# A change to a kernel

A Trainium2 kernel in Tile. Each change is traced through the code before it is run; then its result is given, and at the end why.

## The inputs

From the reference program:

~~~python
D_MODEL = 1024
BATCH = 1
SEQ = 512
DEPTH = 2
HY_WIDTH = D_MODEL // 4
HY_GROUPS = 4
ATT_WIDTH = D_MODEL // 2
ATT_HEADS = 4
ATT_HEAD_DIM = ATT_WIDTH // (2 * ATT_HEADS)
POOL_WINDOWS = (2, 4, 8, 16)
POOL_WIDTH = D_MODEL - HY_WIDTH - ATT_WIDTH
POOL_GROUP = POOL_WIDTH // len(POOL_WINDOWS)
IN_WIDTH = 3 * HY_WIDTH + 3 * ATT_WIDTH + POOL_WIDTH
ROPE_THETA = 500000.0
ROPE_DIM = ATT_HEAD_DIM // 4
Q_BLOCK = 128
HY_EMB = 33
HY_BANDS = (HY_EMB - 1) // 2
HY_FILTER_HIDDEN = 64
HY_DECAY_TARGET = 1e-2
HY_FAST_DECAY = 0.3
HY_SLOW_DECAY = 1.5
HY_SHIFT = 0.0
N_GROUPS = 4
EXPERTS_PER_GROUP = 4
N_EXPERTS = N_GROUPS * EXPERTS_PER_GROUP
TOP_K_IN_GROUP = 2
D_EXPERT = 256
PLE_DIM = 256
LN_EPS = 1e-5
RMS_EPS = 1e-5
DN_ALPHA = (2 * DEPTH) ** 0.25
DN_BETA = (8 * DEPTH) ** -0.25
kernel_name = 'hybrid_hyena_diffattn_pool_hmoe_encoder'
~~~

The reference program's inputs, by name, type and shape:

~~~text
x: float32 [1, 512, 1024]
p: float32 [2, 1, 512, 256]
ln0_g: float32 [1024]
ln0_b: float32 [1024]
w_in: float32 [2, 1024, 2560]
hy_conv_w: float32 [2, 3, 768]
hy_conv_b: float32 [2, 768]
hy_fw1: float32 [2, 33, 64]
hy_fb1: float32 [2, 64]
hy_freq1: float32 [2, 64]
hy_fw2: float32 [2, 64, 64]
hy_fb2: float32 [2, 64]
hy_freq2: float32 [2, 64]
hy_fw3: float32 [2, 64, 512]
hy_bias: float32 [2, 256]
att_lq1: float32 [2, 64]
att_lk1: float32 [2, 64]
att_lq2: float32 [2, 64]
att_lk2: float32 [2, 64]
att_subln_g: float32 [2, 128]
pool_w: float32 [2, 4, 64, 64]
pool_b: float32 [2, 4, 64]
pool_scale: float32 [2, 256]
w_out: float32 [2, 1024, 1024]
ln1_g: float32 [2, 1024]
ln1_b: float32 [2, 1024]
moe_wgc: float32 [2, 1024, 4]
moe_bgc: float32 [2, 4]
moe_wgf: float32 [2, 1024, 16]
moe_bgf: float32 [2, 16]
moe_w1: float32 [2, 16, 1024, 256]
moe_w3: float32 [2, 16, 1024, 256]
moe_w2: float32 [2, 16, 256, 1024]
ple_wg: float32 [2, 1024, 1024]
ple_bg: float32 [2, 1024]
ple_wp: float32 [2, 256, 1024]
ln2_g: float32 [2, 1024]
ln2_b: float32 [2, 1024]
~~~

## The kernel

This version passes the check below. Parts that the changes do not touch are left out, as marked.

~~~python
import contextlib
import math
import numpy as np
import concourse.bass as bass
import concourse.tile as tile
from concourse import mybir
F32 = mybir.dt.float32
F32R = mybir.dt.float32r
BF16 = mybir.dt.bfloat16
I32 = mybir.dt.int32
AF = mybir.ActivationFunctionType
OP = mybir.AluOpType
AX = mybir.AxisListType
PSUM = bass.MemoryType.PSUM
DRAM = bass.MemoryType.DRAM
D = 1024
S = 512
NT = 4
DEPTH = 2
IN_W = 2560
NE = 16
NL = 2
ALPHA = (2 * DEPTH) ** 0.25
LN_EPS = 1e-5
RMS_EPS = 1e-5
MAGIC = 12582912.0
TWO_PI_HI = 6.28125
TWO_PI_LO = 2.0 * math.pi - 6.28125
C_ID = 0
C_TRI = 128
C_ALT = 256
C_COS = 520
C_SIN = 584
C_DESC = 648
C_PINV = 652
C_PW = 684
C_ROW = 686
C_IOTA = 690
C_N = 818
VEC = [
# ... lines 41 to 43 left out
VOFF = {}
# ... lines 45 to 48 left out
NVEC = _o
def two_parts(t):
    def cut(x):
        m, e = np.frexp(x)
        return np.ldexp(np.round(m * 2048), e - 11)
    hi = cut(t)
    return np.stack([hi, cut(t - hi)], 1).astype(np.float32)
def constants():
    f4 = np.float32
# ... lines 58 to 71 left out
    for ct in range(2):
        for half in range(2):
            w = 2 << (2 * ct + half)
            pos = np.concatenate([np.arange(8), np.arange(S - 8, S)])
            lo = np.clip(pos - w // 2, 0, S - 1)
            hi = np.clip(pos + w // 2 - 1, 0, S - 1)
            c[half * 64:half * 64 + 64, C_PINV + ct * 16:C_PINV + ct * 16 + 16] = 1.0 / (hi - lo + 1)
            c[half * 64:half * 64 + 64, C_PW + ct] = 1.0 / w
    c[:, C_ROW:C_ROW + 4] = np.arange(4) * 128 + np.arange(128)[:, None] - S
    c[:, C_IOTA:C_IOTA + 128] = np.arange(128)
# ... lines 82 to 92 left out
    q = np.arange(256)[:, None].astype(np.int64)
    ti = np.zeros((2, 512, 258), np.float64)
    ti[0, :256] = np.cos(th * ((2 * q * m) % 1024))
    ti[0, 256:] = np.sin(th * (((2 * q + 1) * m) % 1024))
    ti[1, :256] = np.sin(th * ((2 * q * m) % 1024))
    ti[1, 256:] = np.cos(th * (((2 * q + 1) * m) % 1024))
    ti[1, :, 256:] = 0.0
    ti[0, :, 257:] = 0.0
    out["tabi"] = two_parts(ti)
    t = np.linspace(0.0, 1.0, S, dtype=f4)[:, None]
    wpos = (f4(2.0 * math.pi) * np.arange(S, dtype=f4)[:, None] / f4(S)).astype(f4)
    bands = np.linspace(1e-4, 15, 16, dtype=f4)[None, :]
    a = (wpos * bands).astype(f4).astype(np.float64)
    z = np.concatenate([t, np.cos(a).astype(f4), -np.sin(a).astype(f4)], -1)
    zp = np.concatenate([z, np.zeros((1, 33), f4)], 0)
    order = np.concatenate([np.arange(0, 257), [512], np.arange(511, 255, -1), [512, 512]])
    out["zt"] = np.ascontiguousarray(zp[order].T.astype(f4))
    deltas = np.linspace(math.log(1e-2) / 1.5, math.log(1e-2) / 0.3, 256, dtype=f4)[None, :]
    win = np.exp((-t * np.abs(deltas)).astype(f4).astype(np.float64)).astype(f4)
    winp = np.concatenate([win, np.zeros((1, 256), f4)], 0)
    i = np.arange(256)
    w4 = np.stack([np.concatenate([winp[i], winp[i + 1]], -1),
                   np.concatenate([winp[511 - i], winp[512 - i]], -1)])
    out["win"] = np.ascontiguousarray(w4.astype(f4))
    return out
SLOT = 1056
HALF = 544
def _view(t, shape):
    if len(shape) == 2:
        return t
    letters = "abcdef"[:len(shape) - 1]
    return t.rearrange(f"p ({' '.join(letters)}) -> p {' '.join(letters)}", **dict(zip(letters, shape[1:])))
def flat(t):
    n = len(t.shape) - 1
    if n == 1:
        return t
    letters = " ".join("abcdef"[:n])
    return t.rearrange(f"p {letters} -> p ({letters})")
class Trunk:
    NSLOT = 33
    NHALF = 7
    FSTEPS = (0, 7), (1, 5), (3, 5), (3, 8)
    P_A = 5, 3
    H = [[4.0, 2, 0, 1], [1.5, 5.5, 1, 1.5]]
    W = [
        [[3, 3.0, 4.0, 1.0, 4, 0, 1, 3],
         [2, 5.5, 1.5, 0.5, 4.0, 1.5, 0, 0],
         [5.5, 3.5, 2.0, 2, 1.0, 3.0, 0.5, 2],
         [3, 3.5, 1.5, 0.5, 6.0, 3.0, 0, 1.0]],
        [[3, 5, 2.5, 0, 3, 1.5, 0, 0],
         [3.0, 3.5, 0, 0, 3.5, 4, 2.0, 0],
         [4.5, 4.0, 0, 1.5, 6.5, 3.0, 0.5, 0.5],
         [3.5, 3, 1, 1.5, 3, 1.0, 2.5, 2]],
    ]
    N = [[5.5, 2.0, 1.5, 2], [5.5, 0, 3.5, 3.5]]
    R = [[3.0, 9.0], [6.0, 7.0]]
    W6 = [[2, 4, 1.5], [2, 2, 0.5]]
    E_END = 10
    PLE_AT = 3, 12
    P_LAST = 8, 4
    P_END = 7, 3
    P_LN = 14, 1
    P_MOE = 14, 3
    APART = [[], [0, 1, 3]]
    ZPE = [[1], [1, 2, 3]]
    def __init__(self, ctx, tc, A, C, out, dbg=None):
        self.ctx, self.tc, self.nc = ctx, tc, tc.nc
        self.A, self.C, self.out, self.dbg = A, C, out, dbg or {}
        pool = lambda name, bufs=1, **kw: ctx.enter_context(tc.tile_pool(name=name, bufs=bufs, **kw))
        self.cp = pool("const")
        self.pp = pool("ps", 8, space=PSUM)
        self.big = pool("big", 2)
        self.slots = pool("slots")
        self.xp = pool("xe", 2)
        self.sm = pool("small", 2)
        self.dp = pool("dram", space=DRAM)
        self.units, self.pos, self.nraw, self.nsplit = [], 0, 0, 0
        self.raws, self.parts, self.pwp, self.kxs, self.sums = {}, {}, {}, {}, {}
        self.ahead_raw, self.ahead_split, self.cap = 4, 2, 1 << 30
        self.cur, self.credit, self.stop, self.fresh, self.last = None, 0.0, 0, False, None
    def s4(self, shape, name, dt=F32):
        n = int(np.prod(shape[1:]))
        return _view(self.slots.tile([128, n], dt, name=name, tag="s4", bufs=self.NSLOT,
                                     padded_shape=[128, SLOT]), shape)
    def s2(self, shape, name, dt=F32):
        n = int(np.prod(shape[1:]))
        return _view(self.slots.tile([128, n], dt, name=name, tag="s2", bufs=self.NHALF,
                                     padded_shape=[128, HALF * 4 // mybir.dt.size(dt)]), shape)
    def ps(self, name):
        return self.pp.tile([128, 512], F32, name=name, tag="bank")
    def dump(self, name, ap):
        if name in self.dbg:
            self.nc.gpsimd.dma_start(self.dbg[name], ap)
    def mm3(self, ps, a, b, start, stop):
        mm = self.nc.tensor.matmul
        mm(ps, a[0], b[0], start=start, stop=False)
        mm(ps, a[0], b[1], start=False, stop=False)
        mm(ps, a[1], b[0], start=False, stop=stop)
    def split(self, hi, lo, src):
        self.nc.scalar.copy(hi, src)
        self.nc.vector.tensor_sub(lo, src, hi.bitcast(F32))
    def add(self, srcs, shape, emit):
        self.units.append((srcs, shape, emit))
    def pump(self, upto_raw, upto_split):
        nc = self.nc
        upto_raw = min(upto_raw, len(self.units) - 1, self.cap)
        while self.nraw <= upto_raw:
            srcs, shape, _ = self.units[self.nraw]
            raw = self.s4([128] + shape, "raw")
            for view, src in srcs:
                nc.sync.dma_start(view(raw), src)
            self.raws[self.nraw] = raw
            self.nraw += 1
        while self.nsplit <= min(upto_split, self.nraw - 1):
            _, shape, _ = self.units[self.nsplit]
            raw = self.raws.pop(self.nsplit)
            hi, lo = self.s4([128] + shape, "whi", F32R), self.s4([128] + shape, "wlo", F32R)
            with self.behind():
                self.split(flat(hi), flat(lo), flat(raw))
            self.parts[self.nsplit] = (hi, lo)
            self.nsplit += 1
    def fill(self, n=1):
        for _ in range(n):
            while self.pos < len(self.units) and not self.work(None):
                pass
        self.credit = 0.0
    def fill_us(self, us):
        self.credit += us
        while self.credit > 0 and self.pos < self.stop:
            self.work(1)
    def work(self, pieces):
        p = self.pos
        if self.cur is None:
            self.pump(p, p)
            self.cur = self.units[p][2](self.parts.pop(p))
            self.fresh = True
        done = 0
        for us in self.cur:
            done += 1
            self.credit -= us
            if self.fresh and us:
                self.fresh = False
                self.pump(p + self.ahead_raw, p + self.ahead_split)
            if done == pieces:
# ... lines 237 to 240 left out
    def row_bcast(self, src, n):
        return bass.AP(tensor=src.tensor, offset=src.offset, ap=[[0, 128], [1, n]])
    def gain(self, g, b):
        out = []
        for src in (g, b):
            t = self.s4([128, 1024], "gain")
            self.nc.sync.dma_start(t, self.row_bcast(src, 1024))
            out.append(t)
        return out
    def rsqrt(self, out, x, scale, eps, n):
        nc = self.nc
        xh = self.sm.tile([128, n], F32, name="rs_x", tag=f"rsx{n}")
# ... lines 253 to 256 left out
        half = self.sm.tile([128, n], I32, name="rs_h", tag=f"rsh{n}")
        nc.vector.tensor_scalar(half, xh.bitcast(I32), 1, None, op0=OP.logical_shift_right)
        y = self.sm.tile([128, n], I32, name="rs_y", tag=f"rsy{n}")
        nc.vector.tensor_scalar(y, half, -1.0, 1597463007.0 + 1073741824.0 - 4194304.0, op0=OP.mult, op1=OP.add)
        y = y.bitcast(F32)
        t = self.sm.tile([128, n], F32, name="rs_t", tag=f"rst{n}")
# ... lines 263 to 270 left out
    def behind(self):
        return self.tc.issue_after(self.last) if self.last is not None else contextlib.nullcontext()
    def ln_stats(self, x):
        nc = self.nc
        rs = self.sm.tile([128, 1], F32, name="lnrs0", bufs=4)
        if self.last is None:
            st = self.sm.tile([128, 2, 6], F32, name="bnst")
            nc.vector.bn_stats(st[:, 0], x[:, 0:512])
            nc.vector.bn_stats(st[:, 1], x[:, 512:1024])
            mv = self.sm.tile([128, 2], F32, name="bnmv")
# ... lines 281 to 286 left out
    def ln(self, x, y, gb, sums, halves=False, eps=LN_EPS):
        nc = self.nc
        mean = sums[0]
        nc.vector.scalar_tensor_tensor(y, x, mean, gb[0], op0=OP.subtract, op1=OP.mult)
        if len(sums) == 3:
            rs = self.sm.tile([128, 1], F32, name="lnrs")
            self.rsqrt(rs, sums[1], sums[2], eps, 1)
        else:
            rs = sums[1]
        for cs in (slice(0, 512), slice(512, 1024)) if halves else (slice(0, 1024),):
            self.last = nc.vector.scalar_tensor_tensor(y[:, cs], y[:, cs], rs, gb[1][:, cs], op0=OP.mult,
                                                       op1=OP.add).ins
    def ln_tile(self, t, eps, apart):
        h, sums = self.h[t], self.sums.pop(t)
        if not apart:
            return self.ln(h, h, self.gb, sums, eps=eps)
        nc = self.nc
        ps = [self.ps("ln") for _ in range(2)]
        cs = [slice(c * 512, (c + 1) * 512) for c in range(2)]
        for c in range(2):
            nc.vector.scalar_tensor_tensor(ps[c], h[:, cs[c]], sums[0], self.gb[0][:, cs[c]], op0=OP.subtract, op1=OP.mult)
        rs = self.sm.tile([128, 1], F32, name="lnrs")
        self.rsqrt(rs, sums[1], sums[2], eps, 1)
        for c in range(2):
            self.last = nc.vector.scalar_tensor_tensor(h[:, cs[c]], ps[c], rs, self.gb[1][:, cs[c]], op0=OP.mult,
                                                       op1=OP.add).ins
    def moments(self, x, sums=None):
        nc = self.nc
        if sums is None:
            sums = self.sm.tile([128, 2], F32, name="lnsum", bufs=4)
            for c in range(2):
                nc.scalar.activation(self.s2([128, 512], "lnsq", BF16), x[:, c * 512:(c + 1) * 512], AF.Copy,
                                     accum_out=sums[:, c:c + 1])
        mean = self.sm.tile([128, 1], F32, name="lnmean", bufs=4)
        neg = self.sm.tile([128, 1], F32, name="lnneg", bufs=4)
        nc.vector.tensor_scalar(neg, sums[:, 0:1], sums[:, 1:2], -1.0 / 1024, op0=OP.add, op1=OP.mult)
        var = self.sm.tile([128, 1], F32, name="lnvar", bufs=4)
        nc.scalar.activation(self.s2([128, 1024], "lnsq", BF16), x, AF.Square, bias=neg, accum_out=var)
        nc.vector.tensor_scalar(mean, neg, -1.0, None, op0=OP.mult)
        return mean, var, 1.0 / 1024
    def transpose_hl(self, src, hi, lo):
        nc = self.nc
        for half in range(2):
            ps = self.ps("tr")
            for k in range(4):
                c = (half * 4 + k) * 128
                nc.tensor.transpose(ps[:, k * 128:(k + 1) * 128], src[:, c:c + 128], self.ident)
            ks = slice(half * 4, half * 4 + 4)
            self.split(hi[:, ks], lo[:, ks], ps.rearrange("p (k n) -> p k n", k=4))
    def stream_tile(self, h, hT, t):
        ts = slice(t * 128, (t + 1) * 128)
        self.transpose_hl(h, hT[0][:, :, ts], hT[1][:, :, ts])
    def new_hT(self):
        return [self.big.tile([128, 8, 512], F32R, name=f"hT{x}", tag="big") for x in range(2)]
    def setup(self):
        nc, A = self.nc, self.A
        cst = self.cst
        self.ident = cst[:, C_ID:C_ID + 128]
        self.alt = cst[:, C_ALT:C_ALT + 258]
        self.cos = cst[:, C_COS:C_COS + 64].rearrange("p (t d) -> p t d", t=NT)
        self.sin = cst[:, C_SIN:C_SIN + 64].rearrange("p (t d) -> p t d", t=NT)
        self.iota = cst[:, C_IOTA:C_IOTA + 128]
        self.ones = self.cp.tile([128, 128], F32, name="ones")
        nc.vector.memset(self.ones, 1.0)
        self.tri_b = self.cp.tile([128, 128], BF16, name="tri_b")
        nc.vector.tensor_copy(self.tri_b, cst[:, C_TRI:C_TRI + 128])
        self.ones_b = self.cp.tile([128, 128], BF16, name="ones_b")
        nc.vector.memset(self.ones_b, 1.0)
    def setup_late(self):
        nc, A = self.nc, self.A
        vr = self.s2([128, 128], "vr")
        for name, rows in VEC:
            src = A[name]
            nc.sync.dma_start(vr[VOFF[name]:VOFF[name] + rows],
                              bass.AP(tensor=src.tensor, offset=src.offset, ap=[[128, rows], [1, 128]]))
        ps = self.ps("vps")
        nc.tensor.transpose(ps[:, :NVEC], vr[:NVEC], self.ident[:NVEC, :NVEC])
        self.vec = self.cp.tile([128, NVEC], F32, name="vec")
        nc.vector.tensor_copy(self.vec, ps[:, :NVEC])
        self.pw = self.cp.tile([128, DEPTH * 2, 128], F32, name="pw")
        nc.vector.memset(self.pw, 0.0)
        for half in range(2):
            src = A["pool_w"]
            nc.sync.dma_start(
                self.pw[half * 64:half * 64 + 64, :, half * 64:half * 64 + 64],
                bass.AP(tensor=src.tensor, offset=src.offset + half * 4096,
                        ap=[[64, 64], [2 * 4096, DEPTH * 2], [1, 64]]))
        for _ in range(2):
            x = self.xp.tile([128, 1024], F32, name="xe", tag="xe")
            nc.vector.memset(x, 0.0)
    def lam(self):
        nc, A = self.nc, self.A
# ... lines 379 to 385 left out
        s = self.sm.tile([128, 2, 2], F32, name="lam_s")
        nc.vector.tensor_reduce(s, lq[:, :, :, 0], axis=AX.X, op=OP.add)
        nc.scalar.activation(s, s, AF.Exp)
        self.nlam = self.cp.tile([128, DEPTH], F32, name="nlam")
# ... lines 390 to 393 left out
    def lam_init(i):
        return 0.8 - 0.6 * math.exp(-0.3 * i)
    def v(self, name, row):
        o = VOFF[name] + row
        return self.vec[:, o:o + 1]
    def filter_hidden(self):
        nc, A = self.nc, self.A
        NP = 516
# ... lines 402 to 413 left out
        for step in (1, 2):
            fr, fb = self.v(f"hy_freq{step}", 0), self.v(f"hy_fb{step}", 0)
            bias = self.sm.tile([128, 1], F32, name="fbias")
            nc.vector.tensor_mul(bias, fr, fb)
            arg = self.hdn
            for h in range(2):
                ps = self.ps("fh")
                hs = slice(h * (NP // 2), (h + 1) * (NP // 2))
                nc.tensor.matmul(ps[:, :NP // 2], w[:k], x[:k, hs], start=True, stop=True)
                if step == 2 and h == 0:
                    arg = self.s2([128, NP], "farg")
                nc.scalar.activation(arg[:, hs], ps[:, :NP // 2], AF.Identity, scale=fr, bias=bias)
# ... lines 426 to 434 left out
    def table(self, name, b, shape):
        out = []
        for x in range(2):
            t = self.s4(shape, name, F32R)
            self.nc.gpsimd.dma_start(t, self.C[name][b, x].rearrange("(n p) f -> p n f", p=128))
            out.append(t)
        return out
    def load_forward(self):
        self.tabf = []
        for b in range(2):
            self.tabf.append(self.table("tabf", b, [128, 2, 512]))
    def load_inverse(self):
        self.tabi = []
        for b in range(2):
            self.tabi.append(self.table("tabi", b, [128, 4, 258]))
    def filters(self, i):
        nc = self.nc
        fold = []
        for nt in range(2):
            fb = []
            for s in range(2):
# ... lines 456 to 458 left out
                base = nt * 128 + s * 258
                lo, hi = i * 64, i * 64 + 64
                for part, off in ((0, base), (1, base + (1 - 2 * s))):
                    nc.tensor.matmul(ps[:, part * 256:(part + 1) * 256], self.hdn[lo:hi, off:off + 128],
                                     self.fw3[lo:hi, part * 256:(part + 1) * 256], start=True, stop=True)
                nc.vector.tensor_mul(w, ps, w)
                fb.append(w)
# ... lines 466 to 478 left out
        for ct in range(2):
            cs = slice(ct * 128, ct * 128 + 128)
            sq = self.sm.tile([128, 2], F32, name="ksum")
            ed = self.sm.tile([128, 2], F32, name="kend")
            banks = []
            for b, pair in enumerate(((0, 1), (3, 2))):
                ps = self.ps("kf")
                for q, src in enumerate(pair):
                    for nt in range(2):
                        self.mm3(ps[:, q * 256:(q + 1) * 256], [x[:, src, cs] for x in fold[nt]],
                                 [x[:, nt, q * 256:(q + 1) * 256] for x in self.tabf[b]], nt == 0, nt == 1)
                scr = self.s2([128, 512], "ksq")
# ... lines 491 to 495 left out
            tot = self.sm.tile([128, 1], F32, name="ktot")
            nc.vector.tensor_add(tot, sq[:, 0:1], sq[:, 1:2])
            rs = self.sm.tile([128, 1], F32, name="krs")
# ... lines 499 to 512 left out
    def add_proj_t(self, i, col, evac):
        w = self.A["w_in"][i]
        st = {}
        def emit(q):
            def f(wp):
                if q == 0:
                    st["ps"] = [self.ps("pj") for _ in range(2)]
                for k in range(4):
                    for c in range(2):
                        self.mm3(st["ps"][c], [x[:, k, c * 128:(c + 1) * 128] for x in wp],
                                 [x[:, q * 4 + k] for x in self.hT], q == 0 and k == 0, q == 1 and k == 3)
                    if q == 1 and k == 3:
                        for c in range(2):
                            evac(c, st["ps"][c])
                    yield 1.28
            return f
        for q in range(2):
            src = w[q * 512:(q + 1) * 512, col:col + 256].rearrange("(k p) n -> p k n", p=128)
            self.add([(lambda r: r, src)], [4, 256], emit(q))
    def add_hyena(self, i, part):
        nc = self.nc
        st = {}
        def evac(c, ps):
            if c == 0:
                st["o"] = self.hx[part] = self.s4([128, 2, 512], f"hx{part}")
            ct = part * 2 + c
            w = [self.v("hy_conv_w", i * 18 + r * 6 + ct) for r in range(3)]
            o = st["o"][:, c]
            nc.scalar.activation(o, ps, AF.Identity, scale=w[1], bias=self.v("hy_conv_b", i * 6 + ct))
            nc.vector.scalar_tensor_tensor(o[:, 1:], ps[:, :511], w[0], o[:, 1:], op0=OP.mult, op1=OP.add)
            nc.vector.scalar_tensor_tensor(o[:, :511], ps[:, 1:], w[2], o[:, :511], op0=OP.mult, op1=OP.add)
        self.add_proj_t(i, part * 256, evac)
    def hyena_conv(self, i, ct):
# ... lines 546 to 551 left out
        ps = self.ps("edt")
        for q in range(4):
            nc.tensor.transpose(ps[:, q * 128:(q + 1) * 128], ed[:, q // 2, (q % 2) * 128:(q % 2) * 128 + 128],
                                self.ident)
        edt = [self.s2([128, 4, 128], "edt", F32R) for _ in range(2)]
        self.split(flat(edt[0]), flat(edt[1]), ps)
        yield
        b1, b2 = self.ps("vf"), self.ps("vf")
        for b, vf in enumerate((b1, b2)):
            for nt in range(2):
                self.mm3(vf, [x[:, b * 2 + nt] for x in edt], [x[:, nt] for x in self.tabf[b]], nt == 0, nt == 1)
        two = lambda t: t.rearrange("p (s n) -> p s n", s=2)
        seg = lambda r, sh: kx[:, r, sh:sh + 2 * (261 - sh)].rearrange("p (s n) -> p s n", s=2)[:, :, 0:256]
        p13 = self.s4([128, 2, 512], "p13")
        p24 = self.s4([128, 2, 513], "p24")
        nc.vector.memset(p24[:, :, 0:1], 0.0)
        nc.vector.tensor_mul(two(p13[:, 0]), two(b1), seg(0, 0))
        nc.vector.tensor_mul(two(p13[:, 1]), two(b1), seg(1, 0))
        nc.vector.tensor_mul(two(p24[:, 0, 1:]), two(b2), seg(1, 1))
        nc.vector.tensor_mul(two(p24[:, 1, 1:]), two(b2), seg(0, 1))
        y = self.s4([128, 2, 2, 256], "yab")
        nc.vector.tensor_sub(y[:, 0, 0], p13[:, 0, 0:256], p24[:, 0, 0:256])
# ... lines 574 to 576 left out
        y512 = self.sm.tile([128, 1], F32, name="y512")
# ... lines 578 to 580 left out
        for b in range(2):
            pt = self.ps("yt")
            for q in range(4):
                nc.tensor.transpose(pt[:, q * 128:(q + 1) * 128], y[:, b, q // 2, (q % 2) * 128:(q % 2) * 128 + 128],
                                    self.ident)
            bs = slice(b * 4, b * 4 + 4)
            self.split(flat(yt[0][:, bs]), flat(yt[1][:, bs]), pt)
# ... lines 588 to 603 left out
    def new_y(self, tile_no, src):
        y = self.s4([128, 2, 512], "YT", F32R)
        self.split(y[:, 0], y[:, 1], src)
        self.YT[tile_no] = y
    def add_pool(self, i):
        def evac(c, ps):
            PD = 16
            u = self.s2([128, 512 + 2 * PD], "pu")
            self.nc.vector.memset(u[:, :PD], 0.0)
            self.nc.vector.memset(u[:, PD + 512:], 0.0)
            self.nc.scalar.copy(u[:, PD:PD + 512], ps)
            self.pu[c] = u
        self.add_proj_t(i, 2304, evac)
    def pool_mix(self, i, c):
        nc = self.nc
        PD = 16
        W = 512 + 2 * PD
# ... lines 621 to 623 left out
        lo, hi, r = 1, W, 1
# ... lines 625 to 644 left out
        bs = self.sm.tile([128, 1], F32, name="pbs")
# ... lines 646 to 651 left out
    def add_head(self, i, j, before=None):
        w = self.A["w_in"][i]
        st = {"w": []}
        def mms(ps, t, q, wp):
            for k in range(2):
                self.mm3(ps[:, :384], [x[:, q * 2 + k, t * 128:(t + 1) * 128] for x in self.hT],
                         [x[:, k] for x in wp], q == 0 and k == 0, q == 3 and k == 1)
        def emit(q):
            def f(wp):
                st["w"].append(wp)
                if before is not None:
                    if q < 3:
                        yield 0.01
                        return
                    self.new_u()
                    before(0)
                    for t in range(NT):
                        self.stream_tile(self.h[t], self.hT, t)
                        if t + 1 < NT:
                            before(t + 1)
                        ps = self.ps("pj")
                        for n, x in enumerate(st["w"]):
                            mms(ps, t, n, x)
                        self.head_evac(t, ps)
                        yield 15.36 if t == NT - 1 else 0
                    return
                if q == 0:
                    st["ps"] = [self.ps("pj") for _ in range(NT)]
                if q == 3:
                    self.new_u()
                for t in range(NT):
                    mms(st["ps"][t], t, q, wp)
                    if q == 3:
                        self.head_evac(t, st["ps"][t])
                    yield 0.96
            return f
# ... lines 688 to 692 left out
    def new_u(self):
        self.uqk = self.s4([128, NT, 4, 64], "uqk")
        self.uv = self.s2([128, NT, 128], "uv")
    def head_evac(self, t, ps):
        self.nc.scalar.copy(flat(self.uqk[:, t]), ps[:, 0:256])
        self.nc.scalar.copy(self.uv[:, t], ps[:, 256:384])
# ... lines 699 to 724 left out
        for nm, src, n, scale in (("qH", sqh, 2, 0.125), ("kk", sk, 2, 1.0), ("qL", sql, 1, 0.125)):
# ... lines 726 to 734 left out
    def attention(self, i, j):
        nc = self.nc
        qH, kk, qL, vh = self.qkv
        st = {}
        sums = self.sm.tile([128, NT, 2], F32, name="smx")
        def scores(t):
            ts = slice(t * 128, (t + 1) * 128)
            mx = self.sm.tile([128, 2], F32, name="mx")
# ... lines 743 to 752 left out
            f = self.sm.tile([128, 1], F32, name="rsm")
# ... lines 754 to 756 left out
        def transposes(t):
            if t % 2 == 0:
                st["aT"] = [self.s4([128, NT, 256], "aT", F32R) for _ in range(2)]
            p = st.pop(t)
            pt = self.ps("at")
            for k in range(NT):
                nc.tensor.transpose(pt[:, k * 128:(k + 1) * 128], p[:, 0, k * 128:(k + 1) * 128], self.ident)
            hs = slice((t % 2) * 128, (t % 2) * 128 + 128)
            self.split(st["aT"][0][:, :, hs], st["aT"][1][:, :, hs], pt.rearrange("p (k n) -> p k n", k=NT))
        def values(half):
            if half == 0:
                st["o"] = self.ps("ov")
            o = st["o"][:, half * 256:(half + 1) * 256]
            for k in range(NT):
                self.mm3(o, [vh[:, x, k] for x in range(2)], [x[:, k] for x in st["aT"]], k == 0, k == NT - 1)
# ... lines 772 to 788 left out
        eps = self.sm.tile([128, NT], F32, name="oeps")
        nc.vector.tensor_mul(eps, sums[:, :, 0], sums[:, :, 0])
        nc.vector.tensor_scalar(eps, eps, -0.5 * RMS_EPS, None, op0=OP.mult)
        g = self.sm.tile([128, 1], F32, name="sg")
# ... lines 793 to 806 left out
        rs = self.sm.tile([128, NT], F32, name="ors")
# ... lines 808 to 820 left out
    def add_mix(self, i, rows, c, first):
# ... lines 822 to 824 left out
        st = {}
        parts = [rows[x:x + 2] for x in range(0, len(rows), 2)]
        def emit(n):
            def f(wp):
                if n == 0:
                    st["ps"] = [self.ps("mo") for _ in range(NT)]
                last = n == len(parts) - 1
                for t in range(NT):
                    for k, r in enumerate(parts[n]):
                        y = self.YT[r]
                        self.mm3(st["ps"][t], [y[:, x, t * 128:(t + 1) * 128] for x in range(2)],
                                 [x[:, k] for x in wp], n == 0 and k == 0, last and k == len(parts[n]) - 1)
                    if last:
                        nc.vector.scalar_tensor_tensor(self.h[t][:, cs], self.h[t][:, cs], ALPHA if first else 1.0,
                                                       st["ps"][t], op0=OP.mult, op1=OP.add)
                    yield 0.64 * len(parts[n])
            return f
        for n, rr in enumerate(parts):
            src = w[rr[0] * 128:(rr[-1] + 1) * 128, cs].rearrange("(k p) n -> p k n", p=128)
            self.add([(lambda r: r, src)], [len(rr), 512], emit(n))
    def add_last_mix(self, i):
        def emit(wp):
            self.wlast = wp
            yield 0.01
        self.add([(lambda r: r, self.A["w_out"][i][640:768])], [1024], emit)
    def last_mix(self, t):
        y = self.YT[5][0]
        self.lm[t] = [self.ps("mo") for _ in range(2)]
        for c in range(2):
            self.mm3(self.lm[t][c], [y[:, x, t * 128:(t + 1) * 128] for x in range(2)],
                     [x[:, c * 512:(c + 1) * 512] for x in self.wlast], True, True)
    def last_sum(self, t):
        h, rs = self.h[t], self.YT[5][1]
        sums = self.sm.tile([128, 2], F32, name="lnsum", bufs=4)
        with self.behind():
            for c in range(2):
                cs = slice(c * 512, (c + 1) * 512)
                self.nc.vector.scalar_tensor_tensor(h[:, cs], self.lm[t][c], rs[:, t:t + 1], h[:, cs], op0=OP.mult,
                                                    op1=OP.add, accum_out=sums[:, c:c + 1])
            self.sums[t] = self.moments(h, sums)
    def norm1(self, i, t):
        self.ln_tile(t, LN_EPS, t in self.APART[0])
        h = self.h[t]
        for dst in (self.hd, self.yd):
            self.nc.gpsimd.dma_start(dst[t * 128:(t + 1) * 128], h)
        self.dump(f"h1_{i}_{t}", h)
    def gate_weights(self, i):
        nc, A = self.nc, self.A
        raw = self.sm.tile([128, 8, 20], F32, name="gwr", bufs=1)
        nc.sync.dma_start(raw[:, :, 0:4], A["moe_wgc"][i].rearrange("(k p) n -> p k n", p=128))
        nc.sync.dma_start(raw[:, :, 4:20], A["moe_wgf"][i].rearrange("(k p) n -> p k n", p=128))
        gb = self.sm.tile([128, 20], F32, name="gb", bufs=1)
        for src, a, n in ((A["moe_bgc"][i], 0, 4), (A["moe_bgf"][i], 4, 16)):
            nc.sync.dma_start(gb[:, a:a + n], self.row_bcast(src, n))
        gw = self.sm.tile([128, 8, 2, 20], F32R, name="gwhl", bufs=1)
        self.split(gw[:, :, 0], gw[:, :, 1], raw)
        self.gate = gw, gb
    def logits(self, half):
        nc = self.nc
        gw, _ = self.gate
        lt = self.ps("lgT")
        hs = slice(half * 256, half * 256 + 256)
        for k in range(8):
            parts = [(40, flat(gw[:, k]), 0), (20, gw[:, k, 0], 1)]
            for n, w, x in parts if k == 0 else parts[::-1]:
                nc.tensor.matmul(lt[:n, hs], w, self.hT[x][:, k, hs], start=(k == 0 and x == 0),
                                 stop=(k == 7 and x == 0))
        ls = self.s2([128, 256], "lgs")
        nc.scalar.copy(ls[:40], lt[:40, hs])
        for x in range(2):
            t = half * 2 + x
            nc.tensor.transpose(self.lps[:, t * 40:(t + 1) * 40], ls[:40, x * 128:(x + 1) * 128],
                                self.ident[:40, :40])
    def rt(self, shape, name, dt=F32):
        return self.sm.tile(shape, dt, name="rt_" + name, bufs=1)
    def route(self, i):
# ... lines 901 to 909 left out
        desc = self.cst[:, None, C_DESC:C_DESC + 4].to_broadcast(B4)
        bc = lambda x: x[:, :, None].to_broadcast(B4)
        red = lambda o, x: nc.vector.tensor_reduce(o, x, axis=AX.X, op=OP.max)
        def first_max(x, m, name):
            red(m, x)
            o = rt(B4, name)
            nc.vector.tensor_tensor(o, x, bc(m), op=OP.is_equal)
            nc.vector.tensor_mul(o, o, desc)
            f = rt([128, NT], name + "f")
            red(f, o)
            nc.vector.tensor_tensor(o, o, bc(f), op=OP.is_equal)
            return o
# ... lines 922 to 940 left out
        M = rt([128, 2, NT, 4, 4], "M")
# ... lines 942 to 944 left out
        M = self.M = M.rearrange("p k t g j -> p k t (g j)")
# ... lines 946 to 948 left out
        rk = self.ps("rk")
        nc.tensor.matmul(rk[:, 0:64], self.tri_b, flat(Mb), start=True, stop=False)
        for t in range(NT - 1):
            n = NT - 1 - t
            nc.tensor.matmul(rk[:, 64 - n * 16:64].rearrange("p (t e) -> p t e", t=n), self.ones_b,
                             Mb[:, t:t + 1].to_broadcast([128, n, 16]), start=False, stop=(t == NT - 2))
        MM = rt([128, 2, NT, 16], "MM")
        nc.vector.tensor_mul(MM, M, rk[:, None, 0:64].to_broadcast([128, 2, 64])
# ... lines 957 to 979 left out
    def one_hots(self, blk, rt):
        nc = self.nc
        rank = self.rank
        if blk:
            rank = rt([128, 2, NT], "rankb")
            nc.vector.tensor_scalar(rank, self.rank, -128.0 * blk, None, op0=OP.add)
        hot = [self.s2([128, NT, 128], "hot", F32R) for k in range(2)]
        for k in range(2):
            nc.vector.tensor_tensor(hot[k], self.iota[:, None, :].to_broadcast([128, NT, 128]),
                                    rank[:, k, :, None].to_broadcast([128, NT, 128]), op=OP.is_equal)
        return hot
    def placed(self, hot, values):
        tb = self.ps("tb")
        for k in range(2):
            for t in range(NT):
                self.nc.tensor.matmul(tb[:, 0:16], hot[k][:, t], values[:, k, t], start=(k == 0 and t == 0),
                                      stop=(k == 1 and t == NT - 1))
        return tb[:, 0:16]
    def row_table(self, blk, hot, rt):
        tok = rt([128, 16], f"tok{blk}", I32)
        tb = self.placed(hot, self.MV)
        self.nc.vector.tensor_scalar(tok, tb, float(S), None, op0=OP.add)
        if blk == 0:
            self.own = rt([128, NL, NT], "own")
            self.nc.vector.scalar_tensor_tensor(
                self.own, self.cst[:, None, C_DESC:C_DESC + 4].to_broadcast([128, NL, NT]), 128.0,
                tb[:, NE - NL:, None].to_broadcast([128, NL, NT]), op0=OP.mult, op1=OP.add)
        return tok
    def gate_table(self, blk, hot, rt):
        gate = rt([128, 16], f"gate{blk}")
        self.nc.vector.tensor_copy(gate, self.placed([x.bitcast(F32) for x in hot], self.MW))
        return gate
    def ple_prep(self, i):
        nc = self.nc
        p = self.s4([128, NT, 256], "p")
        nc.sync.dma_start(p, self.A["p"][i, 0].rearrange("(t p) d -> p t d", p=128))
        self.pT = [self.s4([128, 2, 512], "pT", F32R) for _ in range(2)]
        for k in range(2):
            ps = self.ps("ppt")
            for t in range(NT):
                nc.tensor.transpose(ps[:, t * 128:(t + 1) * 128], p[:, t, k * 128:(k + 1) * 128], self.ident)
            hp = self.s2([128, 512], "hp")
            nc.scalar.activation(hp, ps, AF.Copy, scale=0.5 / ALPHA)
            self.split(self.pT[0][:, k], self.pT[1][:, k], hp)
    def add_pwp(self, i, c):
        cs = slice(c * 512, (c + 1) * 512)
        def emit(wp):
            self.pwp[c] = [self.s4([128, 2, 512], "pwp") for _ in range(2)]
            for t in range(NT):
                ps = self.ps("pw")
                for k in range(2):
                    self.mm3(ps, [x[:, k, t * 128:(t + 1) * 128] for x in self.pT], [x[:, k] for x in wp],
                             k == 0, k == 1)
                self.nc.scalar.copy(self.pwp[c][t // 2][:, t % 2], ps)
                yield 1.28
        self.add([(lambda r: r, self.A["ple_wp"][i][:, cs].rearrange("(k p) n -> p k n", p=128))], [2, 512], emit)
    def ple_tile(self, t, c, z, bias, o):
        nc = self.nc
        nc.vector.tensor_add(o, z, bias)
        nc.scalar.activation(o, o, AF.Tanh, scale=0.5)
        nc.vector.scalar_tensor_tensor(o, o, 1.0, self.pwp[c][t // 2][:, t % 2], op0=OP.add, op1=OP.mult)
    def add_ple(self, i, c, part=None):
# ... lines 1042 to 1044 left out
        st = {}
        def evac(t, ps):
            if part == 0:
                if t % 2 == 0:
                    self.plz[t // 2] = self.s4([128, 2, 512], "plz")
                nc.vector.tensor_add(self.plz[t // 2][:, t % 2], ps, self.bg[:, cs])
            else:
                if part is None and t % 2 == 0:
                    self.plz[t // 2] = self.s4([128, 2, 512], "plz")
                z = self.plz[t // 2]
                self.ple_tile(t, c, ps, z[:, t % 2] if part else self.bg[:, cs], z[:, t % 2])
                if t % 2:
                    nc.gpsimd.dma_start(self.yd[(t - 1) * 128:(t + 1) * 128, cs].rearrange("(t p) n -> p t n", p=128),
                                        z, accum_op=OP.add)
        def emit(q):
            def f(wp):
                if q == qs[0]:
                    st["ps"] = [self.ps("pl") for _ in range(NT)]
                for t in range(NT):
                    for k in range(2):
                        self.mm3(st["ps"][t], [x[:, q * 2 + k, t * 128:(t + 1) * 128] for x in self.hT],
                                 [x[:, k] for x in wp], q == qs[0] and k == 0, q == qs[-1] and k == 1)
                    if q == qs[-1]:
                        evac(t, st["ps"][t])
                    yield 1.28
            return f
        for q in qs:
            src = self.A["ple_wg"][i][q * 256:(q + 1) * 256, cs].rearrange("(k p) n -> p k n", p=128)
            self.add([(lambda r: r, src)], [2, 512], emit(q))
    def gather(self, tok):
        x = self.xp.tile([128, 1024], F32, name="xe", tag="xe")
        self.nc.gpsimd.indirect_dma_start(
            out=x, out_offset=None, in_=self.hd[:, :],
            in_offset=bass.IndirectOffsetOnAxis(ap=tok, axis=0), bounds_check=S - 1, oob_is_err=False)
        return x
    def scatter(self, y, row):
        self.nc.gpsimd.indirect_dma_start(
            out=self.yd[:, :], out_offset=bass.IndirectOffsetOnAxis(ap=row, axis=0),
            in_=y, in_offset=None, bounds_check=S - 1, oob_is_err=False, compute_op=OP.add)
    def add_expert_in(self, i, e):
        nc, A = self.nc, self.A
        st = {}
        def emit(q):
            def f(wp):
                if q == 0:
                    st["ps"] = self.ps("e1")
                for k in range(2):
                    self.mm3(st["ps"], [x[:, q * 2 + k] for x in self.xT[e]], [x[:, k] for x in wp],
                             q == 0 and k == 0, q == 3 and k == 1)
                if q == 3:
                    a = self.s2([128, 256], "act")
                    nc.scalar.activation(a, st["ps"][:, 0:256], AF.Silu)
                    nc.vector.tensor_mul(a, st["ps"][:, 256:512], a)
                    self.act[e] = a
                    del self.xT[e]
                yield 1.28
            return f
        for q in range(4):
            srcs = [((lambda r, s=s: r[:, :, s * 256:(s + 1) * 256]),
                     A[("moe_w1", "moe_w3")[s]][i, e, q * 256:(q + 1) * 256].rearrange("(k p) n -> p k n", p=128))
                    for s in range(2)]
            self.add(srcs, [2, 512], emit(q))
    def expert_act(self, e):
        nc = self.nc
        a = self.act.pop(e)
        pt = self.ps("e2")
        for k in range(2):
            nc.tensor.transpose(pt[:, k * 128:(k + 1) * 128], a[:, k * 128:(k + 1) * 128], self.ident)
        aT = self.s2([128, 2, 256], "actT", F32R)
        self.split(aT[:, 0], aT[:, 1], pt[:, 0:256])
        self.actT[e] = aT
    def add_expert_out(self, i, e):
        nc = self.nc
        st = {}
        def emit(k):
            def f(wp):
                aT = self.actT[e]
                if k == 0:
                    st["ps"] = [self.ps("e3") for _ in range(2)]
                for c in range(2):
                    self.mm3(st["ps"][c], [aT[:, x, k * 128:(k + 1) * 128] for x in range(2)],
                             [x[:, c * 512:(c + 1) * 512] for x in wp], k == 0, k == 1)
                if k == 1 and e >= NE - NL:
                    y = self.yl[e] = [self.s4([128, 1024], "yl", F32R) for _ in range(2)]
                    g = self.gates[:, e:e + 1]
                    for c in range(2):
                        hi, lo = (x[:, c * 512:(c + 1) * 512] for x in y)
                        nc.scalar.activation(hi, st["ps"][c], AF.Copy, scale=g)
                        nc.vector.scalar_tensor_tensor(lo, st["ps"][c], g, hi.bitcast(F32), op0=OP.mult,
                                                       op1=OP.subtract)
                    del self.actT[e]
                elif k == 1:
                    y = self.s4([128, 1024], "ye")
                    for c in range(2):
                        nc.scalar.activation(y[:, c * 512:(c + 1) * 512], st["ps"][c], AF.Copy,
                                             scale=self.gates[:, e:e + 1])
                    self.scatter(y, self.rows[:, e:e + 1])
                    del self.actT[e]
                yield 1.28
            return f
        for k in range(2):
            self.add([(lambda r: r, self.A["moe_w2"][i, e, k * 128:(k + 1) * 128])], [1024], emit(k))
    def expert_x(self, e):
        hi, lo = (self.s4([128, 8, 128], "xT", F32R) for _ in range(2))
        self.transpose_hl(self.xe.pop(e), hi, lo)
        self.xT[e] = (hi, lo)
    def overflow(self, i):
        nc, tc = self.nc, self.tc
        cnt = self.cnt
        small = lambda shape, name, dt=F32: self.sm.tile(shape, dt, name="ov_" + name, bufs=1)
        most = nc.values_load(cnt[0:1, 16:17], min_val=0, max_val=S)
        with tc.If(most > 128):
            tabs = []
            for blk in (1, 2, 3):
                hot = self.one_hots(blk, small)
                tabs.append((self.row_table(blk, hot, small), self.gate_table(blk, hot, small)))
            with tc.For_i(0, NE) as e:
                n = nc.values_load(cnt[0:1, bass.ds(e, 1)], min_val=0, max_val=S)
                for blk in (1, 2, 3):
                    with tc.If(n > 128 * blk):
                        self.overflow_block(i, e, tabs[blk - 1])
    def overflow_block(self, i, e, tab):
        nc, A = self.nc, self.A
        idx = self.sm.tile([128, 2], I32, name="ov_idx", bufs=1)
        for h in range(2):
            nc.vector.tensor_scalar(idx[:, h:h + 1], tab[0][:, bass.ds(e, 1)], 2.0, float(h), op0=OP.mult, op1=OP.add)
        gate = self.sm.tile([128, 1], F32, name="ov_g", bufs=1)
        nc.vector.tensor_copy(gate, tab[1][:, bass.ds(e, 1)])
        halves = lambda x: x[:, :].rearrange("s (h n) -> (s h) n", h=2)
        xT = []
        for h in range(2):
            x = self.s2([128, 512], "ox")
            nc.vector.memset(x, 0.0)
            nc.gpsimd.indirect_dma_start(
                out=x, out_offset=None, in_=halves(self.hd),
                in_offset=bass.IndirectOffsetOnAxis(ap=idx[:, h:h + 1], axis=0), bounds_check=2 * S - 1,
                oob_is_err=False)
            pt = self.ps("ot")
            for k in range(4):
                nc.tensor.transpose(pt[:, k * 128:(k + 1) * 128], x[:, k * 128:(k + 1) * 128], self.ident)
            nc.scalar.copy(x, pt)
            xT.append(x)
        ps = self.ps("oh")
        for k in range(8):
            w = self.s2([128, 512], "ow")
            for s, nm in enumerate(("moe_w1", "moe_w3")):
                nc.sync.dma_start(w[:, s * 256:(s + 1) * 256],
                                  A[nm][i][bass.ds(e, 1), k * 128:(k + 1) * 128].rearrange("o p n -> p (o n)"))
            nc.tensor.matmul(ps, xT[k // 4][:, k % 4 * 128:(k % 4 + 1) * 128], w, start=(k == 0), stop=(k == 7))
        a = self.s2([128, 256], "oact")
        nc.scalar.activation(a, ps[:, 0:256], AF.Silu)
        nc.vector.tensor_mul(a, ps[:, 256:512], a)
        p3 = self.ps("oa")
        for k in range(2):
            nc.tensor.transpose(p3[:, k * 128:(k + 1) * 128], a[:, k * 128:(k + 1) * 128], self.ident)
        aT = self.s2([128, 256], "oaT")
        nc.scalar.copy(aT, p3[:, 0:256])
        for c in range(2):
            y = xT[c]
            po = self.ps("oy")
            for k in range(2):
# ... lines 1206 to 1210 left out
            nc.gpsimd.indirect_dma_start(
                out=halves(self.yd), out_offset=bass.IndirectOffsetOnAxis(ap=idx[:, c:c + 1], axis=0), in_=y,
                in_offset=None, bounds_check=2 * S - 1, oob_is_err=False, compute_op=OP.add)
    def load_stream(self):
        nc = self.nc
        for t in range(NT):
            self.h[t] = self.s4([128, 1024], "h")
            nc.gpsimd.dma_start(self.h[t], self.yd[t * 128:(t + 1) * 128])
    def last_places(self, e):
        h = self.hotT[e] = self.s2([128, NT, 128], "hotT", F32R)
        self.nc.vector.tensor_tensor(h, self.iota[:, None, :].to_broadcast([128, NT, 128]),
                                     self.own[:, e - NE + NL, :, None].to_broadcast([128, NT, 128]), op=OP.is_equal)
    def tail_sum(self, i, t):
        nc = self.nc
        h = self.h[t]
        sums = self.sm.tile([128, 2], F32, name="lnsum", bufs=4)
        with self.behind():
            for c in range(2):
                cs = slice(c * 512, (c + 1) * 512)
                ps = self.ps("el")
                for e in range(NE - NL, NE):
                    for x in range(2):
                        nc.tensor.matmul(ps, self.hotT[e][:, t], self.yl[e][x][:, cs], start=(e == NE - NL and x == 0),
                                         stop=(e == NE - 1 and x == 1 and t not in self.ZPE[i]))
                if t in self.ZPE[i]:
                    nc.tensor.matmul(ps, self.ident, h[:, cs], start=False, stop=True)
                    nc.scalar.activation(h[:, cs], ps, AF.Copy, accum_out=sums[:, c:c + 1])
                    continue
# ... lines 1239 to 1241 left out
    def finish(self, i, t):
        if t == 0:
            self.last = None
            self.tail_sum(i, 0)
        elif t + 1 < NT:
            self.tail_sum(i, t + 1)
        if t == NT - 1:
            self.cap = 1 << 30
        self.ln_tile(t, LN_EPS / ALPHA ** 2, t in self.APART[1])
        if t == 0:
            self.tail_sum(i, 1)
        self.dump(f"h2_{i}_{t}", self.h[t])
    def plan(self, i):
        m = self.marks = getattr(self, "marks", {})
        here = lambda name: m.__setitem__((i, name), len(self.units))
        self.add_head(i, 0, before=lambda t: self.start_norm(i, t))
        self.add_hyena(i, 2)
        self.add_hyena(i, 1)
# ... lines 1260 to 1263 left out
        here("head1")
        self.add_mix(i, (0, 1, 6, 7), 0, True)
        self.add_head(i, 2)
        here("head2")
        self.add_mix(i, (0, 1, 6, 7), 1, True)
        self.add_head(i, 3)
        here("head3")
        for c in range(2):
            self.add_mix(i, (2, 3, 4), c, False)
        here("mix")
        self.add_last_mix(i)
# ... lines 1275 to 1288 left out
    def start_norm(self, i, t):
        if i == 0:
            if t == 0:
                self.ln(self.h[0], self.h[0], self.gb, self.ln_stats(self.h[0]), True)
                self.stats = [None] + [self.ln_stats(self.h[u]) for u in range(1, NT)]
            else:
                with self.behind():
                    self.ln(self.h[t], self.h[t], self.gb, self.stats[t])
            self.dump(f"h0_{t}", self.h[t])
        else:
            self.finish(i - 1, t)
    def fill_to(self, i, name):
        while self.pos < self.marks[i, name]:
            self.fill(1)
    def layer(self, i):
        nc, A = self.nc, self.A
# ... lines 1305 to 1332 left out
        self.gate_weights(i)
        each = lambda: [next(c, None) for c in conv]
        each()
        self.fill(1)
# ... lines 1337 to 1354 left out
        for j in range(4):
            for n in range(1, 9):
                self.fill_us(self.W[i][j][n - 1])
                if n == 6 and j < 3:
                    self.fill_to(i, f"head{j + 1}")
                    self.head_post()
                next(heads[j], None)
                if (j, n) in extra:
                    next(extra[j, n], None)
                if n == 6 and j < 3:
                    self.fill_us(self.W6[i][j])
                    self.head_transpose()
                if n == 7 and j < 3:
                    next(heads[j + 1])
                if (j, n) == (2, 3):
# ... lines 1370 to 1398 left out
        for _ in r:
            pass
        self.xe, self.xT, self.act, self.actT, self.yl, self.hotT, self.plz = {}, {}, {}, {}, {}, {}, {}
        self.ahead_raw, self.ahead_split = self.P_MOE
        for e in range(2):
# ... lines 1404 to 1431 left out
    def build(self):
        nc, A = self.nc, self.A
# ... lines 1434 to 1436 left out
        for t in range(NT):
# ... lines 1438 to 1441 left out
            if t == 0:
                self.gb = self.gain(A["ln0_g"], A["ln0_b"])
                self.cst = self.cp.tile([128, C_N], F32, name="cst")
# ... lines 1445 to 1448 left out
        self.hd = self.dp.tile([S, 1024], F32, name="hd")
        self.yd = self.dp.tile([S, 1024], F32, name="yd")
# ... lines 1451 to 1455 left out
def trunk_kernel(tc, args, consts, out, dbg=None):
    from contextlib import ExitStack
    with ExitStack() as ctx:
        k = Trunk(ctx, tc, args, consts, out, dbg)
        k.build()
_INS = ['x', 'p', 'ln0_g', 'ln0_b', 'w_in', 'hy_conv_w', 'hy_conv_b', 'hy_fw1', 'hy_fb1', 'hy_freq1',
# ... lines 1462 to 1464 left out
def kernel(**inputs):
# ... lines 1466 to 1469 left out
    for name in _INS:
        a = np.ascontiguousarray(inputs[name])
        arrays[f"in_{name}_dram"] = a
        args[name] = nc.dram_tensor(f"in_{name}_dram", a.shape, mybir.dt.from_np(a.dtype), kind="ExternalInput").ap()
    for name, a in constants().items():
        arrays[f"c_{name}_dram"] = a
        cons[name] = nc.dram_tensor(f"c_{name}_dram", a.shape, mybir.dt.from_np(a.dtype), kind="ExternalInput").ap()
    out = nc.dram_tensor("out_0_dram", (1, S, D), F32, kind="ExternalOutput").ap()
# ... lines 1478 to 1482 left out
~~~

## The check

Each version is built for the chip and then run in the instruction-level simulator with its race detector on. The run must end, and the outputs must be finite and agree with the reference within bounds. A version can fail by a data race, a semaphore race, a deadlock, NaN or inf, wrong values, a read of memory that it has not written, or a refusal by the build. The simulator fills memory that was never written with NaN and refuses most reads of bytes that still belong to an earlier tile. Tile gives a tile its slot at its first write; tiles of one tag take their slots in the order in which the code first writes them, while other ready work may be reordered; a deadlock over slots is found when the kernel is built. The race detector takes semaphore waits and drains, with what follows from them, as order. Queue order serves between TensorE's matmuls and transposes, except in the row-tile case below; on another engine it does not order a compute instruction's write after an earlier compute instruction's read, whatever the distance. It also counts as data races, when nothing orders them, two engines on one PSUM bank and 32-partition quadrant, reads included; two matmuls from different row tiles of one tiling mode into one bank and quadrant; and two Pool instructions in which different Q7 cores both read or both write the same 16 partitions, the cores being counted from each operand's start partition. A wait on an engine's compute instruction covers its earlier compute instructions. Most reads of SBUF or PSUM bytes last written under another tensor's name are refused, padding included.

## Change 1, to the kernel above

~~~diff
--- before.py
+++ after.py
@@ -129,7 +129,7 @@
     letters = " ".join("abcdef"[:n])
     return t.rearrange(f"p {letters} -> p ({letters})")
 class Trunk:
-    NSLOT = 33
+    NSLOT = 37
     NHALF = 7
     FSTEPS = (0, 7), (1, 5), (3, 5), (3, 8)
     P_A = 5, 3
~~~

### Trace

1. The diff has one hunk. It sets the class constant `NSLOT` of `Trunk` from 33 to 37. Its printed reader is `s4`, which passes `bufs=self.NSLOT` for tag `s4` of pool `slots`. The shape of a slot stays `padded_shape=[128, SLOT]` with `SLOT = 1056`. No PSUM bank, semaphore, index or instruction is edited.

2. Who uses the tag: raw weights, `whi`, `wlo`, gains, tables, `h`, `uqk`, `aT`, `xT`, `ye`, `yl` and others all come from `s4`. Question: can more slots break an order of first writes? A tile that waited for the release of one of 33 slots may now find a free one among 37. Every release that allowed progress before still comes, and four more places are there beforehand, so this adds no wait. Nothing in the printed code names a slot of tag `s4` by number or relies on two of its tiles sharing bytes. Data hazards per tile are ordered by the framework's own semaphores. This side yields no fault.

3. Next is space, since SBUF is the resource that grows. The Trainium skill's SBUF page gives 224 KiB active per partition on trn2, and about 208 KiB usable after the 16 KiB of DMA descriptor scratch, so about 212,800 bytes. The pool `dram` is in DRAM and the pool `ps` in PSUM, so neither counts.

4. Bytes of the tag `s4` per partition: 1056 elements of 4 bytes are 4224 bytes, which is exactly 33 x 128, so padding adds nothing. Before: 33 x 4224 = 139392. After: 37 x 4224 = 156288. The growth is 16896 bytes, 16.5 KiB.

5. Bytes of tag `s2`: the padded width is `HALF * 4 // size`, so each slot has 544 x 4 = 2176 bytes whatever the dtype. Seven of them make 15232.

6. Bytes of `big`: `self.big.tile([128, 8, 512], F32R, ..., tag="big")` has 8 x 512 x 4 = 16384 bytes, and the pool has two buffers, which gives 32768.

7. Bytes of `xp`: `self.xp.tile([128, 1024], F32, name="xe", tag="xe")` has 4096 bytes, twice, so 8192.

8. Sum of these three pools after the change: 156288 + 15232 = 171520; with 32768 it is 204288; with 8192 it is 212480. That leaves about 350 bytes for the pools `const` and `small` together.

9. What `const` needs from printed lines: `cst` is `[128, C_N]` F32 with `C_N = 818`, so 3272 bytes. `ones` is 512, `tri_b` 256, `ones_b` 256, and `pw` is `[128, DEPTH * 2, 128]` F32, so 4 x 128 x 4 = 2048. These make 6344 bytes, apart from `vec`, `nlam` and whatever the left-out lines of `filter_hidden` hold.

10. What `small` needs from printed lines: `gwr` is 8 x 20 x 4 = 640, `gwhl` is 8 x 2 x 20 x 4 = 1280, `gb` is 80, `rt_M` is 2 x 4 x 16 x 4 = 512 and `rt_MM` another 512, all with one buffer. These come to 3024 bytes, with the many `[128, 1]` statistics on top.

11. Lower bound of the total after the change: 212480 + 6344 + 3024 = 221848 bytes, which is about 9,000 over the roughly 208 KiB. Question: does the same count refuse the passing version? It gives 221848 - 16896 = 204952, which leaves about 7,900 bytes for the tiles not counted. That agrees with the version before being accepted.

12. Could the pools share bytes, so that the sum overstates? In `__init__` each is entered through `ctx.enter_context` and stays open until the `ExitStack` in `trunk_kernel` closes after `k.build()`. All of them are therefore live together, and `bufs` is reserved as a whole per tag. The left-out lines could only add to the sum. Nothing closes this suspicion.

13. Weighing: the extra slots bring no race, wrong value or cycle in the printed lines. The space fault comes first, on every schedule, because allocation takes place while the kernel is built and before any instruction runs. The margin does not hang on unseen tiles, since `cst` alone with its 3272 bytes exceeds the about 350 that remain. The forecast is a refusal by the build for lack of SBUF space.

Verdict before the run: the build refuses it (chance of passing: 3 in 100).

### Result

The version was refused by the build.

~~~text
ValueError: Not enough space for pool "xe" with 8 kb per partition, max_allocated=0 in MemoryType.SB. There was 1.8125 kb per partition left
  Pool allocated at kernel.py:161
  line 1479, in kernel: trunk_kernel(tc, args, cons, out)
  line 1458, in trunk_kernel: with ExitStack() as ctx:
~~~

## Why change 1 failed

Another version passed the same check. Against the failing version (the hunks that bear on the fault; 4 others are left out):

~~~diff
--- before.py
+++ after.py
@@ -129,7 +129,7 @@
     letters = " ".join("abcdef"[:n])
     return t.rearrange(f"p {letters} -> p ({letters})")
 class Trunk:
-    NSLOT = 37
+    NSLOT = 33
     NHALF = 7
     FSTEPS = (0, 7), (1, 5), (3, 5), (3, 8)
     P_A = 5, 3
~~~

The line at fault is `NSLOT = 37`. `s4` passes it as `bufs=self.NSLOT`, and each slot is padded to `SLOT = 1056` four-byte elements, 4224 bytes per partition. Four more slots add 16896 bytes, so tag `s4` grows from 139392 to 156288.

With `s2` (7 x 2176 = 15232), pool `slots` takes 171520, and `big` takes 32768. The message reports that pool `xe` wants 8 KiB and finds 1.8125 KiB, that is 8192 against 1856 bytes, 6336 short.

The sum fits a limit of about 208 KiB, which the SBUF skill page gives as usable: less the 204288 and the 1856, that leaves about 6,700 bytes for pool `const`. Its printed tiles make 6344, and the remaining few hundred are likely `vec` and `nlam` with padding, if `small` is placed after `xe`.

Going back to `NSLOT = 33` frees 16896 bytes, which covers the 6336 and leaves 10560 under that reading. This cures the fault. The rule is that all open pools must fit the usable bytes of a partition at once. It comes from the message, and the number comes from the skill page. In the passing kernel the same `s4` lines stand, protected only by the smaller count.

On a chip. The build refuses this version, so no program exists and nothing reaches a chip.

The trace in hindsight. Step 4 (16896 bytes of growth) with step 8 (about 350 bytes left for `const` and `small`) decided it, and step 9 made it certain, because `cst` alone needs 3272. The lower bound of 221848 in step 11 recounts correctly.

The result agrees with a limit near 212992 and with pools that do not share bytes, as step 12 argued; the message itself prints only the space left, not the limit. The refusal names `xe`, which the trace did not single out. The exact size of `const` and of `small` still rests on left-out lines, and the trace used only lower bounds for them.

To carry over. When a change raises the slot count of a tag with wide padded slots, add up the bytes per partition of every pool open at the same time against the usable SBUF, about 208 KiB on trn2, using printed tiles as a lower bound.
